# A change to a kernel

A Trainium2 kernel in raw Bass. Each change is traced through the code before it is run; then its result is given, and at the end why.

## The inputs

From the reference program:

~~~python
D_MODEL = 1024
BATCH = 1
SEQ = 512
DEPTH = 2
N_MIXERS = 2
RMS_EPS = 1e-6
LN_EPS = 1e-5
CHUNK = 128
A_WIDTH = 2 * D_MODEL
A_GROUPS = 8
A_GROUP_DIM = A_WIDTH // A_GROUPS
B_WIDTH = 3 * D_MODEL // 2
B_HEADS = 12
B_HEAD_DIM = B_WIDTH // B_HEADS
CONV_WIDTH = 4
RG_C = 8.0
N_A_LAYERS = (DEPTH + 1) // 2
N_B_LAYERS = DEPTH // 2
DEPTH_2 = 1
N_MEM = 256
EPS = 1e-6
FOX_HEADS = 8
FOX_HEAD_DIM = 64
FOX_WIDTH = FOX_HEADS * FOX_HEAD_DIM
Q_BLOCK = 128
GDN_HEADS = 4
GDN_HEAD_DIM = 128
GDN_WIDTH = GDN_HEADS * GDN_HEAD_DIM
CHUNK_2 = 64
MIX_WIDTH = FOX_WIDTH + GDN_WIDTH
IN_PROJ_SIZES = (FOX_WIDTH, FOX_WIDTH, FOX_WIDTH, FOX_HEADS,
                 GDN_WIDTH, GDN_WIDTH, GDN_WIDTH, GDN_WIDTH, GDN_HEADS, GDN_HEADS)
IN_PROJ_WIDTH = sum(IN_PROJ_SIZES)
SPLIT_POINTS = tuple(np.cumsum(IN_PROJ_SIZES)[:-1].tolist())
MEM_HEADS = 4
MEM_HEAD_DIM = D_MODEL // MEM_HEADS
D_FF = 2816
FFN_RESIDUAL_WEIGHT = 0.5
_drawn_inputs = setup_inputs
def setup_inputs(seed=0):
    out = dict(first_inputs(seed))
    for name, value in second_inputs(seed + 1).items():
        if name != "x":
            out[name + "_2"] = value
    return out
def setup_inputs(seed=0):
    import zlib
    import numpy as np
    out = dict(_drawn_inputs(seed))
    spreads = {}
    factors = {'a_ln_w': 3.056,
     'a_ln_b': 7.842,
     'b_gate_a_b': 8.0,
     'b_gate_x_b': 8.0,
     'ffn1_pre_norm_2': 3.209,
     'ffn1_post_norm_2': 4.552,
     'gdn_out_norm_2': 5.106,
     'mix_post_norm_2': 4.205,
     'mem_pre_norm_2': 4.91,
     'mem_kv_norm_2': 3.409,
     'mem_post_norm_2': 17.773,
     'ffn2_pre_norm_2': 87.209,
     'ffn2_post_norm_2': 158.943}
    for name, (base, spread) in spreads.items():
        noise = np.random.default_rng([zlib.crc32(name.encode()), seed]).standard_normal(out[name].shape)
        drawn = base * np.exp(spread * noise) if base else spread * noise
        out[name] = __import__('jax').numpy.asarray(drawn.astype(out[name].dtype))
    for name, factor in factors.items():
        out[name] = (out[name] * factor).astype(out[name].dtype)
    return out
~~~

## The kernel

This version passes the check below. Parts that the changes do not touch are left out, as marked.

~~~python
from contextlib import ExitStack
import numpy as np
import concourse.bass as bass
from concourse import mybir
F32 = mybir.dt.float32
F32R = mybir.dt.float32r
I32 = mybir.dt.int32
ALU = mybir.AluOpType
ACT = mybir.ActivationFunctionType
AX = mybir.AxisListType
P = 128
SEQ = 512
TOK = SEQ // P
D = 1024
KD = D // P
# ... lines 16 to 22 left out
FOXH, FOXD = 8, 64
GH, GD = 4, 128
# ... lines 25 to 29 left out
RMS_EPS = 1e-6
# ... lines 31 to 33 left out
SLOT = (0, 6, 12, 17)
RMAX = 22
# ... lines 36 to 50 left out
        self.name, self.rounds, self.tiles = name, rounds, tiles
        self.units = UNITS[tiles]
        self.base = 0
    def used(self, r, j):
        return 4 * (self.base + r) + j + 1
# ... lines 56 to 63 left out
PH = {ph.name: ph for ph in PHASES}
def number(phases):
    base = 0
    for ph in phases:
        ph.base = base
        base += ph.rounds
        assert ph.rounds % 2 == 0
def rounds(eng, ph, body, step=None, last_apart=False):
    before = step.n if step else 0
    for parity in range(2):
# ... lines 74 to 126 left out
    def due(self, name, value):
        return self(name), value + self.start.get(name, 0)
class Chain:
    def __init__(self, eng, sem):
        self.eng, self.sem, self.at, self.n = eng, sem, 0, 0
    def __call__(self, instruction):
        instruction.then_inc(self.sem, 1)
        self.at = self.at + 1
        self.n += 1
        self.eng.wait_ge(self.sem, self.at)
def first(r):
    return isinstance(r, int) and r == 0
def build(nc, dram, out, phases=PHASES, dump=None):
# ... lines 140 to 142 left out
    with ctx:
# ... lines 144 to 147 left out
        XH = place("x_hi", 16, [KD, SEQ], F32R)
        XL = place("x_lo", 32, [KD, SEQ], F32R)
        F = place("branch_out", 32, [KD, SEQ])
        YAT = 48
        RAW = place("raw_weights", 144, [2, RMAX, P])
        WH = place("weights_hi", 166, [RMAX, P], F32R)
        WL = place("weights_lo", 177, [RMAX, P], F32R)
        T = place("temps", 188, [7, SEQ])
        RB = place("rms_rows", 202, [SEQ])
        IDENT = place("ident", 204, [P])
        ONES = place("ones", 204.5, [P])
        V_ = place("vecs", 205, [NVEC])
        SM = place("small_cols", 206.5, [64])
        SC = place("scratch_cols", 206.75, [128])
# ... lines 162 to 164 left out
        PS = [ctx.enter_context(nc.psum_tensor(f"bank{i}", [P, SEQ], F32))[:, :] for i in range(8)]
        S = Sems(nc, ctx)
        due = S.due
        units_ready, units_used = S("units_ready"), S("units_used")
# ... lines 169 to 202 left out
        def split_unit(pool, ph, r, j, parity):
            n, at = ph.units[j], sum(ph.units[:j])
            hi, lo = WH[:, SLOT[j]:SLOT[j] + n, :], WL[:, SLOT[j]:SLOT[j] + n, :]
            raw = RAW[:, parity, at:at + n, :]
            if not (isinstance(r, int) and ph.base + r == 0):
                wait(pool, units_used, 4 * (ph.base - 1) + j + 1 + 4 * r)
            nc.gpsimd.tensor_scalar(hi, raw, 1.0, 0.0, ALU.mult, ALU.add).then_inc(S("units_hi"), 1)
            pool.wait_ge(*due("units_hi", 4 * ph.base + j + 1 + 4 * r))
            nc.gpsimd.tensor_tensor(lo, raw, hi.bitcast(F32), ALU.subtract).then_inc(units_ready, 1)
        def loaded(pool, ph, parity, pair):
            pool.wait_ge(*due(f"raw{parity}", pair * 16 + (8 * ph.base + 16 * parity)))
        def pool_split(pool):
            for ph in phases:
# ... lines 216 to 224 left out
                elif ph.name == "mix_out":
                    pool_fox_lo(pool)
                    pool_levels(pool)
# ... lines 228 to 233 stand in the diff
                        loaded(pool, ph, parity, pair)
                    for j in range(4):
                        if very_first:
                            pool.wait_ge(*due(f"raw_first{j}", 16))
                        split_unit(pool, ph, r, j, parity)
# ... lines 239 to 244 stand in the diff
                pe.wait_ge(units_ready, ph.used(r, j))
                for t in range(ph.units[j]):
                    if ready:
                        ready(k)
                    wh, wl = WH[:, SLOT[j] + t, :], WL[:, SLOT[j] + t, :]
# ... lines 250 to 254 left out
        def tile_pair(pe, ph, banks, xh, xl, ready):
            for k in range(KD):
                ready(k)
                for i in range(2):
# ... lines 259 to 261 left out
                    wh, wl = WH[:, SLOT[j] + t, :], WL[:, SLOT[j] + t, :]
# ... lines 263 to 268 left out
        def token_tiles(pe, ph, r, parity, banks, xh, xl, ready=None, free=None):
            for j in range(4):
# ... lines 271 to 275 left out
                wl = WL[:, SLOT[j]:SLOT[j] + 4, :].rearrange("p t n -> p (t n)")
# ... lines 277 to 287 left out
        def pe_sum(pe, name, acc, ps, count=KD, ntok=TOK):
# ... lines 289 to 292 left out
        def pe_spread(pe, name, diag, ps, n=SEQ):
            pe.wait_ge(*due(f"{name}_diag", 1))
            nc.tensor.matmul(ps[:, 0:n], ONES[:, :], diag, start=True, stop=True).then_inc(S(f"{name}_rows"), 1)
        def inverse_root(step, out_, x, scratch):
            y, z, w = scratch
            step(nc.vector.tensor_scalar(y.bitcast(I32), x.bitcast(I32), -0.5, float(0x5F3759DF), ALU.mult, ALU.add))
            step(nc.vector.tensor_scalar(w, x, -0.5, None, ALU.mult))
            for i in range(3):
# ... lines 301 to 308 stand in the diff
            dve.wait_ge(*due(f"{name}_sum", 1))
# ... lines 310 to 314 left out
        def dve_diag(dve, step, name, diag, n=TOK, at=0):
# ... lines 316 to 320 left out
        def act_split(act, name, k, parity, src, gain, ready, sq_scales=(None,)):
# ... lines 322 to 344 left out
        def act_rows(act, name, ps, dst, n=SEQ):
# ... lines 346 to 407 left out
            def body(r, parity, pair):
                if parity:
                    for i in range(TOK):
                        dve.wait_ge(*due("a_v_free", pair * 4 + (i + 1)))
                        step(nc.vector.bn_stats(BN[:, i, pair, :], A_V[:, i, bass.ds(pair * SEQ, SEQ)]))
# ... lines 413 to 441 left out
            def body(r, parity, pair):
                wait(act, *due("a_tu", r + 1))
                nc.scalar.activation(T[:, 3, :], T[:, 0, :], ACT.Gelu_apprx_tanh).then_inc(S("a_gu"), 1)
                wait(act, *due("a_tg", r + 1))
                nc.scalar.activation(T[:, 4, :], T[:, 1, :], ACT.Tanh, scale=0.5).then_inc(S("a_th"), 1)
                wait(act, *due("a_y", r + 1))
                nc.scalar.activation(A_YH[:, r, :], T[:, 5, :], ACT.Copy).then_inc(S("a_yh"), 1)
# ... lines 449 to 480 left out
            def body(r, parity, pair):
                bank_free(pe, "a_x", r)
                feature_tile(pe, PO, r, range(4), PS[parity], A_YH, A_YL,
                             (lambda k: pe.wait_ge(*due("a_yl", k + 1))) if first(r) else None)
# ... lines 485 to 492 left out
            def body(r, parity, pair):
                dve.wait_ge(units_used, PO.used(r, 3))
                nc.vector.tensor_tensor(X[:, r, :], PS[parity], X[:, r, :], ALU.add).then_inc(S("a_x"), 1)
                dve_split(dve, "s1", r, parity, X[:, r, :], vec("norm1", r), [(PS[5], ACC)])
# ... lines 497 to 715 left out
            def body(r, parity, pair):
                dve.wait_ge(units_used, PBO.used(r, 3))
                nc.vector.tensor_tensor(X[:, r, :], PS[parity], X[:, r, :], ALU.add).then_inc(S("b_x"), 1)
                dve.wait_ge(*due("b_x", r + 1))
                dve_split(dve, "s2", r, parity, X[:, r, :], NG[:, bass.ds(r, 1)], [(PS[4], ACC), (PS[5], ACC2)])
# ... lines 721 to 737 left out
            def body(r, parity, pair):
                wait(act, *due(f"{f}_tg", r + 1))
                nc.scalar.activation(T[:, 2, :], T[:, 0, :], ACT.Silu).then_inc(S(f"{f}_sg"), 1)
                wait(act, *due(f"{f}_y", r + 1))
                nc.scalar.activation(Y_H[:, r, :], T[:, 3, :], ACT.Copy).then_inc(S(f"{f}_yh"), 1)
# ... lines 743 to 756 left out
        def act_branch_tile(act, n, k, parity, src, to=F):
            nc.scalar.activation(to[:, k, :], src, ACT.Copy).then_inc(S(f"{n}_f"), 1)
            if not (isinstance(k, int) and k < 2):
                wait(act, *due(f"{n}_added", k - 1))
            nc.scalar.activation(T[:, parity, :], src, ACT.Square).then_inc(S(f"{n}_sq"), 1)
# ... lines 762 to 771 left out
        def pe_ffn_down(pe, f, n, after=None):
            ph = PH[f"{f}_down"]
            def body(r, parity, pair):
                if first(r):
                    pe.wait_ge(*due(f"{f}_tu", PH[f"{f}_up"].rounds))
                bank_free(pe, f"{n}_sq", r)
                feature_tile(pe, ph, r, range(4), PS[parity], Y_H, Y_L,
                             (lambda k: pe.wait_ge(*due(f"{f}_yl", k + 1))) if first(r) else None)
                if after and isinstance(r, int):
                    after(r)
            rounds(pe, ph, body)
        def act_ffn_down(act, f, n, after=None):
            ph = PH[f"{f}_down"]
            def body(r, parity, pair):
                wait(act, units_used, ph.used(r, 3))
                act_branch_tile(act, n, r, parity, PS[parity])
                if after and isinstance(r, int):
                    after(r)
            rounds(act, ph, body)
        def dve_ffn_down(dve, step, f, n, after=None):
            def body(r, parity, pair):
                dve_branch_tile(dve, n, r, parity)
                if after and isinstance(r, int) and r < 2:
                    after(r)
# ... lines 796 to 798 left out
        def dve_residual(dve, step, n, k, gain, weight, f, pooled=False):
# ... lines 800 to 821 left out
        def dve_join(dve, step, n, gain, weight, nxt, next_gain, bank, f=F, pooled=False):
# ... lines 823 to 829 left out
        def act_join(act, n, nxt, next_gain, before=None, pooled=False):
# ... lines 831 to 935 left out
        PFV, PFQ, PSM, PGQ, PGZ, PMO = (PH[n] for n in ("fox_v", "fox_qk", "small", "gdn_qkv", "gdn_z", "mix_out"))
# ... lines 937 to 939 left out
        GQKV = place("gdn_qkv_t", YAT + 24, [12, SEQ])
        GZ = place("gdn_z_t", YAT + 48, [GH, SEQ])
        R_ = place("token_rows", YAT + 56, [SEQ])
        COLS = place("token_cols", YAT + 58, [TOK, P])
        ZAT = YAT + 64.0625
        G_XB = [place("gdn_xb_a", YAT + 60, [SEQ + 8]), place("gdn_xb_b", ZAT + 28.5, [SEQ + 8])]
# ... lines 946 to 948 left out
        MASKS = place("masks", ZAT + 24, [8, P])
        CM, INC = MASKS[:, 0, :], MASKS[:, 1, :]
        LEVELS = (1, 2, 4, 8, 16, 32)
        F_ROWS, B_ROWS, G_ROWS, E_ROWS = 0, 32, 64, 96
# ... lines 953 to 957 left out
        def pool_mask(pool, i):
            n = [4 * i]
            def done(instruction):
                n[0] += 1
                instruction.then_inc(S("masks"), 1)
                pool.wait_ge(*due("masks", n[0]))
            def keep(m, op, pattern, base, cm, fill=0.0):
                done(nc.gpsimd.affine_select(out=m, in_=m, compare_op=op, fill=fill, base=base, pattern=pattern, channel_multiplier=cm))
            if i < len(LEVELS):
# ... lines 967 to 969 left out
                keep(v, ALU.is_ge, [[-2 * b, P // (2 * b)], [0, 2 * b]], 0, 1)
# ... lines 971 to 978 stand in the diff
                if first(r):
                    pe.wait_ge(*due("f1_sq", KD))
                    pe.wait_ge(*due("mk", KD))
                token_tiles(pe, PFV, r, parity, PS[2:6], XH, XL, lambda k: pe.wait_ge(*due("s3_lo", k + 1)))
# ... lines 983 to 987 left out
            for r in range(2):
                for j in range(4):
                    k = 4 * r + j
                    pe.wait_ge(units_ready, PSM.used(r, j))
                    wh, wl = WH[:, SLOT[j], :], WL[:, SLOT[j], :]
# ... lines 993 to 1004 left out
        NCONV, NTILES = 3 * GH, 4 * GH
# ... lines 1006 to 1025 stand in the diff
            last.then_inc(units_used, 1)
        def dve_mix_read(dve, t):
            ph, r, i = mix_tile(t)
            dve.wait_ge(units_used, ph.used(r, 2 * i + 1))
# ... lines 1030 to 1040 stand in the diff
            for tap in range(3):
                conv = nc.vector.scalar_tensor_tensor(out=acc, in0=G_XB[t % 2][:, 5 + tap:5 + tap + SEQ], scalar=vec("gconv", NCONV * tap + t), in1=acc, op0=ALU.mult, op1=ALU.add)
# ... lines 1043 to 1046 left out
        def dve_mix_gate(dve, t):
            to, x, name = (GQKV[:, t, :], T[:, 2 + t % 2, :], "g_qkv") if t < NCONV else (GZ[:, t - NCONV, :], T[:, 4 + t % 2, :], "g_zs")
            dve.wait_ge(*due("g_th", t + 1))
            nc.vector.scalar_tensor_tensor(out=to, in0=to, scalar=1.0, in1=x, op0=ALU.add, op1=ALU.mult).then_inc(S(name), 1)
# ... lines 1051 to 1055 left out
        def act_mix_end(act, t):
            if t < NCONV:
                act.wait_ge(*due("g_conv", t + 1))
                nc.scalar.activation(GQKV[:, t, :], T[:, 2 + t % 2, :], ACT.Tanh, scale=0.5).then_inc(S("g_th"), 1)
            else:
                act.wait_ge(*due("g_z", t - NCONV + 1))
                nc.scalar.activation(GZ[:, t - NCONV, :], T[:, 4 + t % 2, :], ACT.Tanh, scale=0.5).then_inc(S("g_th"), 1)
# ... lines 1063 to 1135 left out
        STEPS = FOXH * TOK
        def row_of(pe, at, n, i, ps):
            sel = IDENT[at:at + n, at + i:at + i + 1].to_broadcast([n, P])
# ... lines 1139 to 1145 stand in the diff
                        if h >= 1:
                            pe.wait_ge(*due("fx_rowc", h))
                        row_of(pe, F_ROWS, 8, h, PS[7]).then_inc(S("fx_row"), 1)
# ... lines 1149 to 1153 left out
                if 0 <= j < STEPS:
# ... lines 1155 to 1158 left out
                        last = nc.tensor.transpose(PS[2 + j % 2][:, kt * P:(kt + 1) * P], FP[:, j % 2, kt * P:(kt + 1) * P], IDENT[:, :])
# ... lines 1160 to 1167 stand in the diff
                pe.wait_ge(*due("fx_oc", h // 2))
            half = slice(64 * (h % 2), 64 * (h % 2) + 64)
# ... lines 1170 to 1173 left out
        def dve_fox(dve, step):
# ... lines 1175 to 1177 left out
            for i in range(STEPS + 1):
# ... lines 1179 to 1182 left out
                if i < STEPS:
# ... lines 1184 to 1187 left out
                    if i >= 2:
                        dve.wait_ge(*due("fx_e", i - 1))
                    nc.vector.scalar_tensor_tensor(out=s[:, 0:n], in0=PS[i % 2][:, 0:n], scalar=COLS[:, qt, F_ROWS + h:F_ROWS + h + 1], in1=T[:, h % 2, 0:n], op0=ALU.add, op1=ALU.subtract).then_inc(S("fx_sv"), 1)
                    dve.wait_ge(*due("fx_sv", i + 1))
                    step(nc.vector.tensor_tensor(s[:, n - P:n], s[:, n - P:n], CM, ALU.add))
# ... lines 1193 to 1205 stand in the diff
                ph, r = (PGQ, r) if r < PGQ.rounds else (PGZ, r - PGQ.rounds)
                if j == 0:
                    loaded(pool, ph, r % 2, r // 2)
                split_unit(pool, ph, r, j, r % 2)
            for u in range(4):
                unit(u)
            for i in range(STEPS):
# ... lines 1213 to 1222 stand in the diff
                nc.gpsimd.tensor_tensor(XL[:, m, :], FQ[:, m, :], XH[:, m, :].bitcast(F32), ALU.subtract).then_inc(S("fx_lo"), 1)
        def act_fox(act):
            MXC, SUMC = SC[:, 0:32], SC[:, 32:64]
            for i in range(STEPS + 3):
                h, qt = divmod(i, TOK)
                if i < STEPS:
# ... lines 1229 to 1237 left out
                    nc.scalar.activation(FP[:, i % 2, 0:n], FS[:, i % 2, 0:n], ACT.Exp, bias=MXC[:, i:i + 1], accum_out=SUMC[:, i:i + 1]).then_inc(S("fx_e"), 1)
# ... lines 1239 to 1246 stand in the diff
                    act.wait_ge(*due("fx_t", j + 1))
                    if jh >= 2 and jq == 0:
                        act.wait_ge(*due("fx_o", jh - 1))
                    nc.scalar.activation(FPT[:, jh % 2, 0:jq + 1, jq * P:(jq + 1) * P], PS[2 + j % 2][:, 0:(jq + 1) * P].rearrange("p (k q) -> p k q", q=P), ACT.Copy).then_inc(S("fx_pt"), 1)
# ... lines 1251 to 1269 left out
        GR = place("gdn_g_rows", ZAT, [GH, SEQ])
        GC = place("gdn_level", ZAT, [TOK, SEQ])
        GO = place("gdn_o_t", ZAT, [GH, SEQ])
        EG = place("gdn_exp_g", ZAT + 8, [GH, SEQ])
        GKB = place("gdn_k_beta", ZAT + 16, [GH, SEQ])
# ... lines 1275 to 1277 left out
        NC = SM[:, 32:64]
        CE = COLS[:, :, 104:124].rearrange("p t (a h) -> p t a h", h=GH)
        heads = lambda ap: ap.rearrange("p (h c) -> p h c", h=GH)
# ... lines 1281 to 1303 stand in the diff
            nc.vector.tensor_tensor(
# ... lines 1305 to 1332 stand in the diff
                    pe.wait_ge(*due("g_lt1", p - 1))
# ... lines 1334 to 1339 stand in the diff
                    last = nc.tensor.matmul(PS[2 + p % 2][:, h * P:(h + 1) * P], GQKV[:, 4 + h, tile_of(p)], GQKV[:, h, tile_of(p)], start=True, stop=True)
# ... lines 1341 to 1347 left out
        def dve_turned_k(dve, p):
            dve.wait_ge(*due("g_ktt", p + 1))
# ... lines 1350 to 1410 stand in the diff
                for p in range(TOK):
                    if n == 0:
                        pool.wait_ge(*due("g_lt1", p + 1))
                        if p == 0:
                            pool.wait_ge(*due("g_dec", TOK))
                    else:
                        pool.wait_ge(*due("g_u", (n - 1) * TOK + p + 1))
# ... lines 1418 to 1423 stand in the diff
                        nc.gpsimd.tensor_tensor(GQKV[:, h, :], GQKV[:, h, :], EG[:, h, :], ALU.mult).then_inc(S("g_qe"), 1)
# ... lines 1425 to 1511 left out
        def pe_chunks(pe):
# ... lines 1513 to 1529 left out
            for p in range(TOK):
# ... lines 1531 to 1553 left out
                    last = nc.tensor.matmul(PS[2 + p % 2][:, hh], new[:, hh], GAT[:, p, hh], start=p == 0 and h == 0, stop=h == GH - 1)
# ... lines 1555 to 1562 stand in the diff
                last = nc.tensor.matmul(PS[7][:, 4 * h + p:4 * h + p + 1], T[:, p % 2, tile_of(h)], ONES[:, 0:1], start=True, stop=True)
            last.then_inc(S("go_sums"), 1)
# ... lines 1565 to 1570 stand in the diff
                act.wait_ge(*due("g_w", p + 1))
                nc.scalar.activation(GWN[:, p, :], PS[p % 2], ACT.Copy, scale=-1.0).then_inc(S("g_wn"), 1)
                act.wait_ge(*due("g_uraw", p + 1))
                nc.scalar.activation(GU_[:, p, :], PS[2 + p % 2], ACT.Copy).then_inc(S("g_uu"), 1)
            for p in range(TOK):
                act.wait_ge(*due("c_o", p + 1))
                nc.scalar.activation(GO[:, :, tile_of(p)], heads(PS[2 + p % 2]), ACT.Copy).then_inc(S("c_oc"), 1)
# ... lines 1578 to 1616 left out
                nc.vector.tensor_tensor(XL[:, 4 + h, :], T[:, 4 + h % 2, :], XH[:, 4 + h, :].bitcast(F32), ALU.subtract).then_inc(S("mx_lo"), 1)
        PMV, PMQ, PMEMO = (PH[n] for n in ("mem_v", "mem_q", "mem_o"))
        F2 = place("branch_out_2", YAT, [KD, SEQ])
# ... lines 1620 to 1626 left out
        def pe_branch(pe, ph, n, ready=None):
            def body(r, parity, pair):
                for i in range(2):
                    if not (isinstance(r, int) and r < 2):
                        pe.wait_ge(*due(f"{n}_sq", r * 2 + (i - 3)))
                    feature_tile(pe, ph, r, (2 * i, 2 * i + 1), PS[2 * parity + i], XH, XL, ready if first(r) and i == 0 else None)
            rounds(pe, ph, body)
        def act_branch(act, ph, n, to):
            def body(r, parity, pair):
                for i in range(2):
                    wait(act, units_used, ph.used(r, 2 * i + 1))
                    if not (isinstance(r, int) and r == 0):
                        wait(act, *due(f"{n}_added", r * 2 + (i - 1)))
                    nc.scalar.activation(to[:, r * 2 + i, :], PS[2 * parity + i], ACT.Copy).then_inc(S(f"{n}_f"), 1)
                    nc.scalar.activation(T[:, i, :], PS[2 * parity + i], ACT.Square).then_inc(S(f"{n}_sq"), 1)
            rounds(act, ph, body)
        def dve_branch(dve, ph, n):
# ... lines 1644 to 1660 left out
        def dve_mem_prepare(dve):
            dve.wait_ge(*due("mem_in", 32))
            for k in range(KD):
                dve.wait_ge(*due("m2_hi", k + 1))
                nc.vector.scalar_tensor_tensor(out=MXL[:, k, :], in0=MRAW[:, k, :], scalar=vec("mem_kv", k), in1=MXH[:, k, :].bitcast(F32), op0=ALU.mult, op1=ALU.subtract).then_inc(S("m2_lo"), 1)
        def pe_mem_kv(pe):
            def values(r, parity, pair):
                if first(r):
                    pe.wait_ge(*due("m2_lo", KD))
                def free(i):
                    if not (isinstance(r, int) and r < 2):
                        pe.wait_ge(*due("mv", pair * 2 + (i - 1)))
                token_tiles(pe, PMV, r, parity, PS[4:6], MXH, MXL, None, free)
                if first(r):
# ... lines 1675 to 1803 left out
        def _(pe):
# ... lines 1805 to 1814 left out
            if reached("mix_out"):
# ... lines 1816 to 1818 left out
# ... lines 1819 to 1825 stand in the diff
                pe_branch(pe, PMEMO, "mo", lambda k: pe.wait_ge(*due("ma_lo", k + 1)))
# ... lines 1827 to 1839 left out
        def _(act):
# ... lines 1841 to 1855 left out
            if reached("mix_out"):
# ... lines 1857 to 1859 left out
# ... lines 1860 to 1866 stand in the diff
                act_branch(act, PMEMO, "mo", F2)
# ... lines 1868 to 1875 left out
        def _(dve):
# ... lines 1877 to 1891 left out
            if reached("mix_out"):
# ... lines 1893 to 1895 left out
# ... lines 1896 to 1902 stand in the diff
                dve_branch(dve, PMEMO, "mo")
# ... lines 1904 to 1917 left out
def _cols(w, m):
    k = w.shape[0] // P
# ... lines 1920 to 1925 stand in the diff
# ... lines 1926 to 1929 left out
def layout(i):
# ... lines 1931 to 1943 left out
        both = np.concatenate([i[f"{f}_w_gate_2"][0], i[f"{f}_w_up_2"][0]], 1)
# ... lines 1945 to 1947 left out
    FOX, GDN = FOXH * FOXD, GH * GD
    at = np.cumsum([0, FOX, FOX, FOX, FOXH, GDN, GDN, GDN, GDN, GH, GH])
    part = [w[:, at[n]:at[n + 1]] for n in range(10)]
# ... lines 1951 to 1954 left out
    a["small"] = _cols(small, 0).reshape(P, 2, 4 * P).transpose(1, 0, 2)
# ... lines 1956 to 1962 stand in the diff
    a["mem_q"], a["mem_o"] = _tiles(i["mem_w_q_2"][0], pairs), _tiles(i["mem_w_o_2"][0], pairs)
# ... lines 1964 to 1990 left out
~~~

## The check

Each version is built for the chip and then run in the instruction-level simulator with its race detector on. The run must end, and the outputs must be finite and agree with the reference within bounds. A version can fail by a data race, a semaphore race, a deadlock, NaN or inf, wrong values, a read of memory that it has not written, or a refusal by the build. The simulator fills memory that was never written with NaN and refuses most reads of bytes that still belong to an earlier tile.

## Change 1, to the kernel above

~~~diff
--- before.py
+++ after.py
@@ -228,6 +228,9 @@
                     pool_gates(pool)
                 elif ph.name == "ffn2_up":
                     after_first = lambda: pool_residuals(pool, "mo", "mem_post", 1.0, F2)
+                if ph.name == "mix_out":
+                    pool_mix_out(pool)
+                    continue
                 def body(r, parity, pair, ph=ph, after_first=after_first):
                     very_first = isinstance(r, int) and ph.base + r == 0
                     if not very_first:
@@ -239,6 +242,14 @@
                     if first(r) and after_first:
                         after_first()
                 rounds(pool, ph, body)
+        def pool_mix_out(pool):
+            def body(r, parity, pair):
+                if first(r):
+                    return
+                loaded(pool, PMO, parity, pair)
+                for j in range(4):
+                    split_unit(pool, PMO, r, j, parity)
+            rounds(pool, PMO, body)
         def feature_tile(pe, ph, r, js, ps, xh, xl, ready=None):
             k, last_k = 0, sum(ph.units[j] for j in js) - 1
             for j in js:
@@ -301,8 +312,8 @@
                 step(nc.vector.tensor_tensor(z, y, w, ALU.mult))
                 step(nc.vector.tensor_tensor(z, z, y, ALU.mult))
                 step(nc.vector.scalar_tensor_tensor(out=out_ if i == 2 else y, in0=z, scalar=1.5, in1=y, op0=ALU.add, op1=ALU.mult))
-        def scratch(n):
-            return [PS[7][:, 128:128 + n], SC[:, 0:n], SC[:, 32:32 + n]]
+        def scratch(n, at=0):
+            return [PS[7][:, 128:128 + n], SC[:, at:at + n], SC[:, at + 32:at + 32 + n]]
         def bank_cols(n, i=0):
             return PS[7][:, 224 + 32 * i:224 + 32 * i + n]
         def dve_column(dve, step, name, ps, width, eps, n=TOK, col=None):
@@ -971,8 +982,8 @@
                 keep(v, ALU.is_ge, [[2 * b, P // (2 * b)], [0, 2 * b]], b - 1, -1)
                 keep(v, ALU.is_ge, [[0, P // (2 * b)], [1, 2 * b]], -b, 0)
                 return
-            done(nc.gpsimd.memset(INC, 1.0))
-            keep(INC, ALU.is_ge, [[1, P]], 0, -1)
+            done(nc.gpsimd.memset(INC, 0.0))
+            keep(INC, ALU.is_ge, [[1, P]], 0, -1, fill=-1e30)
         N_MASKS = 4 * len(LEVELS) + 2
         def pe_mix_in(pe):
             def fox_v(r, parity, pair):
@@ -1006,20 +1017,23 @@
         def mix_tile(t):
             r, i = divmod(t, 2)
             return (PGQ, r, i) if t < NCONV else (PGZ, r - NCONV // 2, i)
+        def mix_bank(t):
+            return PS[5 + t % 2] if t < NCONV else PS[5 if t % 2 == 0 else 0]
         def pe_mix_half(pe, t, half):
             ph, r, i = mix_tile(t)
             if half == 0 and t == 0:
                 pe.wait_ge(*due("cols", 1))
-            if half == 0 and t >= 2:
-                if t - 1 <= NCONV:
-                    pe.wait_ge(*due("g_xb", t - 1))
-                else:
-                    pe.wait_ge(*due("g_z", t - 1 - NCONV))
+            if half == 0 and 2 <= t <= NCONV:
+                pe.wait_ge(*due("g_xb", t - 1))
+            elif half == 0 and t == NCONV + 1:
+                pe.wait_ge(*due("fx_sv", STEPS))
+            elif half == 0 and t > NCONV:
+                pe.wait_ge(*due("g_z", t - 1 - NCONV))
             j = 2 * i + half
             pe.wait_ge(units_ready, ph.used(r, j))
             for q in range(4):
                 k = 4 * half + q
-                wh, wl, ps = WH[:, SLOT[j] + q, :], WL[:, SLOT[j] + q, :], PS[5 + t % 2]
+                wh, wl, ps = WH[:, SLOT[j] + q, :], WL[:, SLOT[j] + q, :], mix_bank(t)
                 nc.tensor.matmul(ps, wh, XH[:, k, :], start=k == 0, stop=False)
                 nc.tensor.matmul(ps, wl, XH[:, k, :], start=False, stop=False)
                 last = nc.tensor.matmul(ps, wh, XL[:, k, :], start=False, stop=k == KD - 1)
@@ -1030,11 +1044,11 @@
             if t < NCONV:
                 if t >= 2:
                     dve.wait_ge(*due("g_conv", t - 1))
-                nc.vector.tensor_tensor(G_XB[t % 2][:, 8:8 + SEQ], PS[5 + t % 2], RB[:, :], ALU.mult).then_inc(S("g_xb"), 1)
+                nc.vector.tensor_tensor(G_XB[t % 2][:, 8:8 + SEQ], mix_bank(t), RB[:, :], ALU.mult).then_inc(S("g_xb"), 1)
             else:
                 if t >= NCONV + 2:
                     dve.wait_ge(*due("g_zs", t - NCONV - 1))
-                nc.vector.tensor_tensor(T[:, 4 + t % 2, :], PS[5 + t % 2], RB[:, :], ALU.mult).then_inc(S("g_z"), 1)
+                nc.vector.tensor_tensor(T[:, 4 + t % 2, :], mix_bank(t), RB[:, :], ALU.mult).then_inc(S("g_z"), 1)
         def dve_mix_taps(dve, t):
             dve.wait_ge(*due("g_c0", t + 1))
             acc = T[:, 2 + t % 2, :]
@@ -1139,7 +1153,7 @@
             return nc.tensor.matmul(ps, sel, R_[at:at + n, :], start=True, stop=True)
         def pe_fox(pe):
             pe.wait_ge(*due("fk", PFQ.rounds))
-            for i in range(STEPS + 5):
+            for i in range(STEPS + 2):
                 h, qt = divmod(i, TOK)
                 if i < STEPS:
                     if qt == 0:
@@ -1160,8 +1174,14 @@
                     last.then_inc(S("fx_t"), 1)
                 if i >= 8 and qt == 0:
                     fox_out(pe, h - 2)
-                if i < 2 * NTILES:
+                if i < 2 * NCONV:
                     pe_mix_half(pe, *divmod(i, 2))
+                elif i > 2 * NCONV:
+                    if i <= STEPS:
+                        pe_square_sums(pe, i - 2 * NCONV - 1)
+                    if i >= STEPS:
+                        pe_mix_half(pe, NCONV, i - STEPS)
+            fox_out(pe, FOXH - 1)
         def fox_out(pe, h):
             pe.wait_ge(*due("fx_pt", TOK * (h + 1)))
             if h >= 2 and h % 2 == 0:
@@ -1193,13 +1213,12 @@
                     step(nc.vector.reduce_max(MXC[:, i:i + 1], s[:, 0:n], axis=AX.X))
                     nc.vector.tensor_scalar(MXC[:, i:i + 1], MXC[:, i:i + 1], -1.0, None, ALU.mult).then_inc(S("fx_nm"), 1)
                 t = i // 2
-                if i % 2 == 0 and 0 <= t - 2 < NTILES:
+                if i % 2 == 0 and 0 <= t - 2 < NCONV:
                     dve_mix_gate(dve, t - 2)
-                if i % 2 and t < NTILES:
+                if i % 2 and t < NCONV:
                     dve_mix_read(dve, t)
                 elif i % 2 == 0 and 1 <= t <= NCONV:
                     dve_mix_taps(dve, t - 1)
-            dve_mix_gate(dve, NTILES - 1)
         def pool_fox(pool):
             def unit(u):
                 r, j = divmod(u, 4)
@@ -1213,10 +1232,12 @@
                 n = (i % TOK + 1) * P
                 pool.wait_ge(*due("fx_r", i + 1))
                 nc.gpsimd.tensor_scalar(FP[:, i % 2, 0:n], FP[:, i % 2, 0:n], SC[:, 32 + i:33 + i], None, ALU.mult).then_inc(S("fx_p"), 1)
-                if i + 4 < 2 * NTILES:
+                if i < 2 * NCONV:
                     unit(i + 4)
                 if i % 4 == 3 and i // 4 <= len(LEVELS):
                     pool_mask(pool, i // 4)
+            for u in range(2 * NCONV + 4, 2 * NTILES):
+                unit(u)
         def pool_fox_lo(pool):
             for m in range(FOXH // 2):
                 pool.wait_ge(*due("fx_hi", m + 1))
@@ -1239,8 +1260,10 @@
                 t = i // 2 - 1
                 if i % 2 == 0 and 0 <= t < NCONV:
                     act_mix_start(act, t)
-                elif i % 2 and 0 <= t < NTILES:
+                elif i % 2 and 0 <= t < NCONV:
                     act_mix_end(act, t)
+                if 2 * NCONV <= i < STEPS:
+                    act_square(act, i - 2 * NCONV)
                 j = i - 3
                 if 0 <= j < STEPS:
                     jh, jq = divmod(j, TOK)
@@ -1281,23 +1304,25 @@
         across = lambda col: col.unsqueeze(2).to_broadcast([P, GH, P])
         every = lambda mask: mask.unsqueeze(1).to_broadcast([P, GH, P])
         tile_of = lambda p: slice(p * P, (p + 1) * P)
-        def pe_norms(pe, name, src_ready, count, n_cols):
-            for j in range(count):
-                pe.wait_ge(*due(src_ready, j + 1))
-                for i in range(TOK):
-                    last = nc.tensor.matmul(PS[7][:, 4 * j + i:4 * j + i + 1], T[:, j % 2, tile_of(i)], ONES[:, 0:1], start=True, stop=True)
-                last.then_inc(S(f"{name}_sums"), 1)
-        def pe_spreads(pe, name, count):
-            for j in range(count):
-                pe.wait_ge(*due(f"{name}_diags", j + 1))
-                if j >= 2:
-                    pe.wait_ge(*due(f"{name}_scaled", j - 1))
-                nc.tensor.matmul(PS[4 + j % 2], ONES[:, :], T[:, 2 + j % 2, :], start=True, stop=True).then_inc(S(f"{name}_spread"), 1)
-        def act_squares(act, name, tiles):
-            for j, tile in enumerate(tiles):
-                if j >= 2:
-                    act.wait_ge(*due(f"{name}_sums", j - 1))
-                nc.scalar.activation(T[:, j % 2, :], tile, ACT.Square).then_inc(S(f"{name}_sq"), 1)
+        NORMED = 2 * GH
+        def act_square(act, j):
+            act.wait_ge(*due("g_qkv", j + 1))
+            if j >= 2:
+                act.wait_ge(*due("gl_sums", j - 1))
+            nc.scalar.activation(T[:, 4 + j % 2, :], GQKV[:, j, :], ACT.Square).then_inc(S("gl_sq"), 1)
+        def pe_square_sums(pe, j):
+            pe.wait_ge(*due("gl_sq", j + 1))
+            if j == 0:
+                pe.wait_ge(*due("g_xb", NCONV))
+            for i in range(TOK):
+                last = nc.tensor.matmul(PS[6][:, 4 * j + i:4 * j + i + 1], T[:, 4 + j % 2, tile_of(i)], ONES[:, 0:1], start=True, stop=True)
+            last.then_inc(S("gl_sums"), 1)
+        SPREAD_BANKS = {"gl": (2, 6), "go": (4, 5)}
+        def pe_spread_tile(pe, name, j):
+            pe.wait_ge(*due(f"{name}_diags", j + 1))
+            if j >= 2:
+                pe.wait_ge(*due(f"{name}_scaled", j - 1))
+            nc.tensor.matmul(PS[SPREAD_BANKS[name][j % 2]], ONES[:, :], T[:, 2 + j % 2, :], start=True, stop=True).then_inc(S(f"{name}_spread"), 1)
         def dve_diags(dve, name, cols, j):
             if j >= 2:
                 dve.wait_ge(*due(f"{name}_spread", j - 1))
@@ -1305,28 +1330,52 @@
                 heads(T[:, 2 + j % 2, :]), every(IDENT[:, :]),
                 cols[:, 4 * j:4 * j + 4].unsqueeze(2).to_broadcast([P, TOK, P]), ALU.mult).then_inc(S(f"{name}_diags"), 1)
         def pe_gdn_products(pe):
-            pe.wait_ge(*due("fx_e", STEPS))
-            pe_norms(pe, "gl", "gl_sq", 8, 32)
-            for h in range(GH):
+            def g_row(h):
                 if h >= 2:
                     pe.wait_ge(*due("g_er", h - 1))
-                elif h == 0:
+                row_of(pe, G_ROWS, GH, h, PS[1 + 2 * (h % 2)]).then_inc(S("g_row"), 1)
+            def b_row(h):
+                if h < 2:
+                    pe.wait_ge(*due("g_er", h + 3))
+                else:
+                    pe.wait_ge(*due("g_kb", h - 1))
+                row_of(pe, B_ROWS, GH, h, PS[1 + 2 * (h % 2)]).then_inc(S("g_brow"), 1)
+            z = lambda n, half: pe_mix_half(pe, NCONV + n, half)
+            spread = lambda j: pe_spread_tile(pe, "gl", j)
+            pe.wait_ge(*due("fx_sv", STEPS))
+            g_row(0)
+            g_row(1)
+            z(1, 0)
+            g_row(2)
+            g_row(3)
+            spread(0)
+            spread(1)
+            z(1, 1)
+            spread(2)
+            spread(3)
+            z(2, 0)
+            spread(4)
+            spread(5)
+            z(2, 1)
+            spread(6)
+            spread(7)
+            z(3, 0)
+            b_row(0)
+            b_row(1)
+            z(3, 1)
+            b_row(2)
+            b_row(3)
+            for p in range(TOK):
+                if p == 0:
                     pe.wait_ge(*due("fx_oc", FOXH // 2))
-                row_of(pe, G_ROWS, GH, h, PS[h % 2]).then_inc(S("g_row"), 1)
-            pe_spreads(pe, "gl", 8)
-            for h in range(GH):
-                if h >= 2:
-                    pe.wait_ge(*due("g_kb", h - 1))
-                row_of(pe, B_ROWS, GH, h, PS[2 + h % 2]).then_inc(S("g_brow"), 1)
-            for p in range(TOK):
-                if p < 2:
-                    pe.wait_ge(*due("gl_scaled", 8))
+                elif p == 1:
+                    pe.wait_ge(*due("g_z", 3))
                 else:
                     pe.wait_ge(*due("g_vb", p - 1))
                 for h in range(GH):
                     last = nc.tensor.transpose(PS[4 + p % 2][:, h * P:(h + 1) * P], GQKV[:, 8 + h, tile_of(p)], IDENT[:, :])
                 last.then_inc(S("g_vt"), 1)
-            pe.wait_ge(*due("g_er", GH))
+            pe.wait_ge(*due("g_z", GH))
             pe.wait_ge(*due("g_kb", GH))
             for p in range(TOK):
                 if p >= 2:
@@ -1334,6 +1383,8 @@
                 for h in range(GH):
                     last = nc.tensor.matmul(PS[p % 2][:, h * P:(h + 1) * P], GQKV[:, 4 + h, tile_of(p)], GKB[:, h, tile_of(p)], start=True, stop=True)
                 last.then_inc(S("g_kk"), 1)
+                if p == 0:
+                    pe.wait_ge(*due("gl_scaled", NORMED))
                 if p >= 2:
                     pe.wait_ge(*due("g_at", p - 1))
                 for h in range(GH):
@@ -1350,61 +1401,87 @@
             nc.vector.tensor_tensor(heads(GKE[:, p, :]), heads(PS[6 + p % 2]), across(CE[:, p, 1, :]), ALU.mult).then_inc(S("g_ke"), 1)
             nc.vector.tensor_tensor(heads(GKT[:, p, :]), heads(PS[6 + p % 2]), across(CE[:, p, 2, :]), ALU.mult).then_inc(S("g_kt"), 1)
         def act_gdn_products(act):
-            act.wait_ge(*due("g_qkv", NCONV))
-            act_squares(act, "gl", [GQKV[:, j, :] for j in range(8)])
+            def decay(p):
+                act.wait_ge(*due("g_dec", p + 1))
+                if p >= 2:
+                    act.wait_ge(*due("g_lt1", p - 1))
+                    act.wait_ge(*due("g_at", p - 1))
+                for h in range(GH):
+                    last = nc.scalar.activation(T[:, DEXP[p % 2], tile_of(h)], T[:, DEC[p % 2], tile_of(h)], ACT.Exp, bias=NGC[:, p * GH + h:p * GH + h + 1])
+                last.then_inc(S("g_dexp"), 1)
             nc.scalar.activation(CE[:, :, 0, :], COLS[:, :, G_ROWS:G_ROWS + GH], ACT.Exp).then_inc(S("g_ce"), 1)
             nc.scalar.activation(CE[:, :, 2, :], COLS[:, :, E_ROWS:E_ROWS + GH], ACT.Exp).then_inc(S("g_ce"), 1)
             for h in range(GH):
                 act.wait_ge(*due("g_row", h + 1))
-                nc.scalar.activation(GR[:, h, :], PS[h % 2], ACT.Copy).then_inc(S("g_gr"), 1)
-                nc.scalar.activation(EG[:, h, :], PS[h % 2], ACT.Exp).then_inc(S("g_er"), 1)
+                nc.scalar.activation(GR[:, h, :], PS[1 + 2 * (h % 2)], ACT.Copy).then_inc(S("g_gr"), 1)
+                nc.scalar.activation(EG[:, h, :], PS[1 + 2 * (h % 2)], ACT.Exp).then_inc(S("g_er"), 1)
+            for n in range(3):
+                act_mix_end(act, NCONV + n)
+            decay(0)
+            act_mix_end(act, NCONV + 3)
             act_fox_hi(act)
-            for p in range(TOK):
-                act.wait_ge(*due("g_dec", p + 1))
-                if p >= 2:
-                    act.wait_ge(*due("g_lt1", p - 1))
-                    act.wait_ge(*due("g_at", p - 1))
-                nc.scalar.activation(T[:, DEXP[p % 2], :], T[:, DEC[p % 2], :], ACT.Exp).then_inc(S("g_dexp"), 1)
-        DEC, DEXP = (0, 4), (1, 5)
+            for p in range(1, TOK):
+                decay(p)
+        DEC, DEXP = (0, 3), (1, 2)
+        NGC = SC[:, 64:64 + TOK * GH]
         def dve_gdn_products(dve, step):
-            def decay_exponent(p):
-                for h in range(GH):
-                    last = nc.vector.tensor_scalar(T[:, DEC[p % 2], h * P:(h + 1) * P], GR[:, h, tile_of(p)], COLS[:, p, G_ROWS + h:G_ROWS + h + 1], 0.0, ALU.subtract, ALU.min)
-                last.then_inc(S("g_dec"), 1)
+            def masked_rows(p):
+                if p == 0:
+                    dve.wait_ge(*due("g_gr", GH))
+                elif p == 1:
+                    dve.wait_ge(*due("gl_spread", NORMED))
+                nc.vector.tensor_tensor(heads(T[:, DEC[p % 2], :]), GR[:, :, tile_of(p)], every(INC), ALU.add).then_inc(S("g_dec"), 1)
+            def beta_keys(h):
+                dve.wait_ge(*due("g_brow", h + 1))
+                nc.vector.tensor_tensor(GKB[:, h, :], GQKV[:, 4 + h, :], PS[1 + 2 * (h % 2)], ALU.mult).then_inc(S("g_kb"), 1)
+            z_read = lambda n: dve_mix_read(dve, NCONV + n)
+            z_gate = lambda n: dve_mix_gate(dve, NCONV + n)
             x = PS[7][:, 96:128]
-            dve.wait_ge(*due("gl_sums", 8))
-            step(nc.vector.tensor_scalar(x, PS[7][:, 0:32], 4 * RMS_EPS, None, ALU.add))
-            inverse_root(step, NC, x, scratch(32))
+            dve.wait_ge(*due("gl_sums", NORMED))
+            step(nc.vector.tensor_scalar(x, PS[6][:, 0:32], 4 * RMS_EPS, None, ALU.add))
+            inverse_root(step, NC, x, scratch(32, 64))
             step(nc.vector.tensor_scalar(NC[:, 0:16], NC[:, 0:16], GD ** -0.5, None, ALU.mult))
             dve_diags(dve, "gl", NC, 0)
-            for j in range(8):
-                if j < 7:
+            z_read(0)
+            step(nc.vector.tensor_scalar(NGC.rearrange("p (t h) -> p t h", h=GH), COLS[:, :, G_ROWS:G_ROWS + GH], -1.0, None, ALU.mult))
+            for j in range(NORMED):
+                if j < NORMED - 1:
                     dve_diags(dve, "gl", NC, j + 1)
                 dve.wait_ge(*due("gl_spread", j + 1))
-                nc.vector.tensor_tensor(GQKV[:, j, :], GQKV[:, j, :], PS[4 + j % 2], ALU.mult).then_inc(S("gl_scaled"), 1)
-            dve.wait_ge(*due("gl_scaled", 8))
+                nc.vector.tensor_tensor(GQKV[:, j, :], GQKV[:, j, :], PS[SPREAD_BANKS["gl"][j % 2]], ALU.mult).then_inc(S("gl_scaled"), 1)
+                if j == 1:
+                    z_gate(0)
+                elif j == 2:
+                    z_read(1)
+                elif j == 4:
+                    z_gate(1)
+                elif j == 6:
+                    z_read(2)
+            dve.wait_ge(*due("gl_scaled", NORMED))
             dve.wait_ge(*due("g_ce", 2))
             step(nc.vector.tensor_tensor(CE[:, :, 1, :], CE[:, :, 0, :], COLS[:, :, B_ROWS:B_ROWS + GH], ALU.mult))
-            dve.wait_ge(*due("g_er", GH))
-            decay_exponent(0)
-            for h in range(GH):
-                dve.wait_ge(*due("g_brow", h + 1))
-                nc.vector.tensor_tensor(GKB[:, h, :], GQKV[:, 4 + h, :], PS[2 + h % 2], ALU.mult).then_inc(S("g_kb"), 1)
-            decay_exponent(1)
+            dve.wait_ge(*due("masks", N_MASKS))
+            masked_rows(0)
+            z_gate(2)
+            beta_keys(0)
+            beta_keys(1)
+            z_read(3)
+            masked_rows(1)
+            beta_keys(2)
+            beta_keys(3)
+            z_gate(3)
             for p in range(TOK):
                 dve.wait_ge(*due("g_vt", p + 1))
                 nc.vector.scalar_tensor_tensor(out=heads(GVB[:, p, :]), in0=heads(PS[4 + p % 2]), scalar=0.5, in1=across(COLS[:, p, B_ROWS:B_ROWS + GH]), op0=ALU.mult, op1=ALU.mult).then_inc(S("g_vb"), 1)
-            dve.wait_ge(*due("masks", N_MASKS))
             for p in range(TOK):
                 decay = T[:, DEXP[p % 2], :]
                 dve.wait_ge(*due("g_dexp", p + 1))
-                step(nc.vector.tensor_tensor(heads(decay), heads(decay), every(INC), ALU.mult))
                 dve.wait_ge(*due("g_kk", p + 1))
                 nc.vector.tensor_tensor(GLT[:, p, :], PS[p % 2], decay, ALU.mult).then_inc(S("g_lt1"), 1)
                 dve.wait_ge(*due("g_qk", p + 1))
                 nc.vector.tensor_tensor(GAT[:, p, :], PS[2 + p % 2], decay, ALU.mult).then_inc(S("g_at"), 1)
                 if p + 2 < TOK:
-                    decay_exponent(p + 2)
+                    masked_rows(p + 2)
             dve.wait_ge(*due("fx_lo", FOXH // 2))
         def pool_levels(pool):
             for n, b in enumerate(LEVELS):
@@ -1418,6 +1495,10 @@
                         if n == 1:
                             pool.wait_ge(*due("g_s", p + 1))
                     nc.gpsimd.tensor_tensor(heads(GC[:, p, :]), heads(GLT[:, p, :]), every(MASKS[:, 2 + n, :]), ALU.mult).then_inc(S("g_c"), 1)
+                if n >= 2:
+                    if n == 2:
+                        loaded(pool, PMO, 0, 0)
+                    split_unit(pool, PMO, 0, n - 2, 0)
                 if n == 1:
                     for h in range(GH):
                         pool.wait_ge(*due("g_qk", TOK))
@@ -1555,8 +1636,50 @@
                 last.then_inc(S("c_o"), 1)
                 if p:
                     pe_go_sums(pe, p - 1)
+            pe.wait_ge(*due("fx_lo", FOXH // 2))
+            pe_mix_out_unit(pe, 0, 0)
             pe_go_sums(pe, TOK - 1)
-            pe_spreads(pe, "go", GH)
+            pe_mix_out_unit(pe, 0, 1)
+            pe_spread_tile(pe, "go", 0)
+            pe_spread_tile(pe, "go", 1)
+            pe.wait_ge(*due("c_oc", TOK - 1))
+            pe_mix_out_unit(pe, 0, 2)
+            pe_spread_tile(pe, "go", 2)
+            pe_spread_tile(pe, "go", 3)
+            pe.wait_ge(*due("c_oc", TOK))
+            pe_mix_out_unit(pe, 0, 3)
+        def out_bank(t):
+            return PS[t if t < 6 else t - 6]
+        def pe_mix_out_unit(pe, r, j):
+            t, part = 4 * (r // 2) + j, r % 2
+            pe.wait_ge(units_ready, PMO.used(r, j))
+            for q in range(4):
+                k = 4 * part + q
+                if r == 1 and j == 0:
+                    pe.wait_ge(*due("mx_lo", q + 1))
+                wh, wl, ps = WH[:, SLOT[j] + q, :], WL[:, SLOT[j] + q, :], out_bank(t)
+                nc.tensor.matmul(ps, wh, XH[:, k, :], start=k == 0, stop=False)
+                nc.tensor.matmul(ps, wl, XH[:, k, :], start=False, stop=False)
+                last = nc.tensor.matmul(ps, wh, XL[:, k, :], start=False, stop=k == KD - 1)
+            last.then_inc(units_used, 1)
+        def pe_mix_out(pe):
+            for j in range(4):
+                pe_mix_out_unit(pe, 1, j)
+            for j in range(4):
+                if j < 2:
+                    pe.wait_ge(*due("go_scaled", GH))
+                else:
+                    pe.wait_ge(*due("mx_sq", j - 1))
+                pe_mix_out_unit(pe, 2, j)
+            for j in range(4):
+                pe_mix_out_unit(pe, 3, j)
+        def act_mix_out(act):
+            for t in range(KD):
+                act.wait_ge(units_used, PMO.used(1 + 2 * (t // 4), t % 4))
+                act_branch_tile(act, "mx", t, t % 2, out_bank(t), F2)
+        def dve_mix_out(dve):
+            for t in range(KD):
+                dve_branch_tile(dve, "mx", t, t % 2)
         def pe_go_sums(pe, p):
             pe.wait_ge(*due("go_sq", p + 1))
             for h in range(GH):
@@ -1565,6 +1688,8 @@
         def pool_gates(pool):
             for p in range(TOK):
                 pool.wait_ge(*due("go_sq", p + 1))
+                if p == 0:
+                    pool.wait_ge(*due("g_zs", GH))
                 nc.gpsimd.tensor_tensor(GO[:, :, tile_of(p)], GO[:, :, tile_of(p)], GZ[:, :, tile_of(p)], ALU.mult).then_inc(S("go_gated"), 1)
         def act_chunks(act):
             for p in range(TOK):
@@ -1819,7 +1944,7 @@
                 pe_gdn_products(pe)
                 pe_levels(pe)
                 pe_chunks(pe)
-                pe_branch(pe, PMO, "mx", lambda k: pe.wait_ge(*due("mx_lo", max(k - 3, 1))))
+                pe_mix_out(pe)
             if reached("mem_o"):
                 pe_mem_kv(pe)
                 pe_mem_attention(pe)
@@ -1860,7 +1985,7 @@
                 act_levels(act)
                 act_chunks(act)
                 act_mem_prepare(act)
-                act_branch(act, PMO, "mx", F2)
+                act_mix_out(act)
             if reached("mem_o"):
                 act_mem_kv(act)
                 act_mem_attention(act)
@@ -1896,7 +2021,7 @@
                 dve_levels(dve, step)
                 dve_chunks(dve, step)
                 dve_mem_prepare(dve)
-                dve_branch(dve, PMO, "mx")
+                dve_mix_out(dve)
             if reached("mem_o"):
                 dve_mem_kv(dve, step)
                 dve_mem_attention(dve, step)
@@ -1920,6 +2045,8 @@
     return w[:, m * P:(m + 1) * P].reshape(k, P, P).transpose(1, 0, 2)
 def _tiles(w, order):
     return np.stack([np.concatenate([_cols(w, a), _cols(w, b)], 1).reshape(P, -1) for a, b in order])
+def _halves(w):
+    return np.stack([np.concatenate([_cols(w, m)[:, 4 * part:4 * part + 4] for m in range(at, at + 4)], 1).reshape(P, -1) for at in (0, 4) for part in (0, 1)])
 def _singles(w):
     return np.stack([_cols(w, m).reshape(P, -1) for m in range(w.shape[1] // P)])
 def _moving(w):
@@ -1956,7 +2083,7 @@
     qkv = np.concatenate(part[4:7], 1)
     a["gdn_qkv"] = _tiles(qkv, [(m, m + 1) for m in range(0, 12, 2)])
     a["gdn_z"] = _tiles(part[7], [(0, 1), (2, 3)])
-    a["mix_out"] = _tiles(i["w_out_2"][0], [(m, m + 1) for m in range(0, 8, 2)])
+    a["mix_out"] = _halves(i["w_out_2"][0])
     pairs = [(m, m + 1) for m in range(0, 8, 2)]
     kv = i["mem_w_kv_2"][0]
     a["mem_k"], a["mem_v"] = _tiles(kv[:, :D], pairs), _moving(kv[:, D:])
~~~

### Trace

1. The hunks in order.
 - `pool_split`/`pool_mix_out`: the pool's mix_out rounds; round 0 moves into `pool_levels`.
 - `scratch(n, at)`: scratch columns in SC can be offset.
 - `pool_mask`: INC becomes additive (0 or -1e30).
 - `mix_bank`, `pe_mix_half`, `dve_mix_read`: z tiles 12 and 14 use PS[5], 13 and 15 use PS[0].
 - `pe_fox`, `dve_fox`, `pool_fox`, `act_fox`: z tiles leave the loop, except tile 12 on PE and units 24 to 27 on the pool; squares go to T[4], T[5] and their sums to PS[6].
 - `pe_gdn_products` and its ACT and DVE partners: new interleaving; g and beta rows in PS[1]/PS[3], gl spreads in PS[2]/PS[6], DEC (0,3), DEXP (1,2), NGC at SC[64:80].
 - `pool_levels`, `pe_chunks`, `pe_mix_out`, `act_mix_out`, `dve_mix_out`: the output projection by k halves, in banks 0 to 5 and then 0, 1.
 - `pool_gates`: waits for g_zs.
 - `_halves`: weight order for mix_out.

2. Weight order. `_halves` yields rounds (at 0, part 0), (0, 1), (4, 0), (4, 1), each with four m of four k tiles. `pe_mix_out_unit` uses t = 4*(r//2)+j and k = 4*(r%2)+q. These agree, and the total is 4 x [P, 2048], as with the old pairs.

3. Fox loop with STEPS = 32, NCONV = 12. PE at i = 0..23 does conv halves, at i = 25..32 `pe_square_sums(0..7)`, at i = 32, 33 tile 12. ACT squares j = 0..7 at i = 24..31. PE at i = 25 needs gl_sq 1, which ACT gives at i = 24 after g_qkv 1, long done. The line that sets the PE's transpose lag j is left out; ACT's j = i-3 fits a PE lag of at most 2 with the shorter loop. `fox_out(6)` runs at i = 32 and `fox_out(7)` after the loop.
 Is PS[6] free for the sums? `pe.wait_ge(*due("g_xb", NCONV))` covers tile 11. Tile 12 in PS[5] waits for g_xb 11, which is tile 10's read.

4. Pool units. u = 0..3 come first, u = 4..27 at i < 24, and 28..31 after. Unit 28 needs unit 24 used (PE i = 32); 30 needs `z(1, 0)`; 31 needs `z(1, 1)`. PE needs 28 to 31 only from `z(2, 0)` on. There is no cycle, and units_used rises in the order its consumers count.

5. Does the new product interleaving deadlock? PE: g_row 0, 1, z(1,0), g_row 2, 3 (need g_er 1, 2 from ACT), spreads 0, 1, z(1,1). DVE: diags 0, z_read 0, diags 1, scale 0, diags 2, scale 1, z_gate 0 (g_th 13, from ACT after g_z 1). Middle: z_read(1) at j = 2 needs z(1,1), issued before spread(2); z_read(2) at j = 6 needs z(2,1), issued before spread(6). Last: z_read(3) needs z(3,1), after b_row 0, 1, which need only g_er 3, 4; b_row(2) needs g_kb 1, given before z_read(3). ACT's `decay(0)` needs g_dec 1, which precedes z_gate(2). The order completes.

6. Banks there. PS[3] for g_row(1): `fox_out(7)` waited fx_pt 32, so ACT has read the transposes. PS[1]: fx_sv 32. PS[6] for spread(1): gl_diags follows the DVE's read of the sums. vt in PS[4] waits fx_oc 4, in PS[5] g_z 3; kk in PS[0] waits g_z 4; qk in PS[2] waits gl_scaled 8. All close.

7. T and SC. z_read(0) writes T[4] after gl_sums 8. `masked_rows(1)` writes T[3] after gl_spread 8. `decay(1)` writes T[2] after g_dec 2. NGC overlaps the scratch at 64, but is written after the root through `step`. Masked entries give exp(-1e30 - g) = 0; kept ones have exponent g_i - g_j. The values agree with the old mask, provided g falls along the row as the old `min` allowed.

8. XH reuse: z tiles read all of XH, and `act_fox_hi` overwrites XH[0:4]. It stands after `act_mix_end(act, NCONV + 3)`, which waits g_z 4, itself after tile 15's units_used. Closed; XL follows through fx_hi.

9. Round 0 of mix_out in `pe_chunks`: PS[2] waits c_oc 3, PS[3] waits c_oc 4. PS[0] and PS[1] depend on chunk lines left out. Round 0's `start=k == 0` group stays open until round 1; the go spreads use PS[4], PS[5] and the sums PS[7], so no other start falls in those banks.

10. `pe_mix_out`, rounds 2 and 3: t = 4 in PS[4] and t = 5 in PS[5] after go_scaled; t = 6 in PS[0] after mx_sq 1; t = 7 in PS[1] after mx_sq 2. ACT reads t = 4 after PMO.used(3, 0), in two instructions, Copy to F2 and Square to T[0], the latter behind `mx_added` 3. Reuse inside the phase closes.

11. Who next writes PS[4] and PS[5]? The PE program runs `pe_mix_out(pe)` and then `pe_mem_kv(pe)`. There, `values` issues `token_tiles(pe, PMV, r, parity, PS[4:6], MXH, MXL, None, free)`. Its waits: for first(r), m2_lo KD; `free` does nothing for r < 2. The old mix_out branch used `PS[2 * parity + i]`, banks 0 to 3, so PS[4:6] were not pending then. Now they hold output tiles 4 and 5.
 Does m2_lo order this? `dve_mem_prepare` runs before `dve_mix_out`, so m2_lo 8 says nothing of mx reads. Does units_ready? Pool's mem_v split waits only for units_used (PE's own counts), units_hi (Pool's own) and the raw DMA, as far as printed. PE's own mx_sq waits stop at 2, while the read of tile 4 is mx_sq 5 and of tile 5 mx_sq 6.

12. Could another phase come before `values` and wait? `values` holds the m2_lo wait, which the first reader of MXH/MXL needs, so it appears to be first. The rest of `pe_mem_kv`, and the pool's hooks at the start of mem_v, are left out; only a wait there that covers ACT's reads up to mx_sq 6 would close this. In time, PE has 36 matmuls between the end of tile 4 and the write, so ACT will usually be finished, but nothing printed orders them. The Trainium skill's PSUM page says the hardware does not arbitrate between TensorE and ScalarE on one bank and quadrant, and asks for a semaphore guard by bank.

13. The tail: mx_f, mx_sq and mx_added still total 8; the pool's rounds 1 to 3 follow `pool_gates`, whose g_zs 4 arrives from z_gate(3).

14. Weighing: order, counts, weight layout and the products' banks close. The open place is PS[4] and PS[5]: ACT's reads of output tiles 4 and 5 against the first mem_v matmuls, with no wait between. The forecast is a data race on those banks; doubt remains only over left-out lines.

Verdict before the run: it fails with a data race (chance of passing: 22 in 100).

### Result

The version failed with a data race.

~~~text
PsumBankConflict: PSUM bank conflict (core 0): PE WRITE(bank4) and the earlier Activation READ(bank4) both use PSUM bank 4, partitions 0-31, and nothing orders them: the earlier instruction is Activation instruction #571 and engine PE is only synchronized with Activation instructions through #565.
Prior Instruction I-9387 : ACT Activation wait:S[f1_added]>=11 out=[dt.float32@temps_56_set:[[3584, 128], [1, 512]]] in=[dt.float32@bank4_set:[[512, 128], [1, 512]], 0, 1, 0] func=ActivationFunctionType.Square  update:S[f1_sq]++1
Current Instruction I-6828 :  PE Matmult wait:S[units_ready]>=425 out=[dt.float32@bank4_set:[[512, 128], [1, 512]]] in=[dt.float32r@weights_hi_54_set:[[2816, 128], [1, 512]], dt.float32r@mem_hi_119_set:[[2048, 128], [1, 128]]] start_tensor_calc=True stop_tensor_calc=False tile_size=(128, 128) tile_position=(0, 0) 
~~~

## Trying a fix

Step 11 found this fault. The message's ACT Square, #571, waiting for `f1_added` 11, is output tile 4 reading `bank4`; PE knows ACT only through #565, two tiles short of tile 3, and its Matmult is the first of `values`. The repair must supply a wait on the mix_out reads.

~~~diff
--- before.py
+++ after.py
@@ -1792,4 +1792,5 @@
             def values(r, parity, pair):
                 if first(r):
+                    pe.wait_ge(*due("mx_sq", KD))
                     pe.wait_ge(*due("m2_lo", KD))
                 def free(i):
~~~

`mx_sq` 8 comes after both ACT reads of every output tile, so banks 4 and 5 are free for `values`, and so are banks 0 and 1 with tiles 6 and 7. ACT and DVE run their mix_out parts before their mem_kv parts, so the wait should be met without later PE work. The risks are a left-out dependence in `dve_branch_tile` and a later fault that the stop at bank 4 hid. Chance of passing: 85 in 100.

The patched version passed the check.

The run confirms that a wait on `mx_sq` in `values` orders the two ends of the conflict, and that the ACT and DVE work behind it needs nothing later from PE; the patched version was not run on a chip. It cures the fault but adds more order than banks 4 and 5 need: `mx_sq` 6 covers them. Waiting for 8 gives up the overlap of the first mem_v matmuls with ACT's reads of tiles 6 and 7. The lines that show who next writes banks 0 and 1, which hold tiles 6 and 7, are left out; with a wait for 6, PE would still need to be ordered after the reads behind `mx_sq` 7 and 8 before that write.

## Why change 1 failed

The deciding rule is the one the Trainium skill's PSUM page gives: guard PSUM by bank and quadrant, since a chip does not arbitrate; overlapping accesses would raise `PSUM_COLLISION` and corrupt the read. How often they would overlap on a chip was not measured. Before the change the output projection used banks 0 to 3, so `values` could write `PS[4:6]` without any wait on its reads.

The trace in hindsight. Step 11 decided it and holds. Step 12's count of 36 matmuls holds (three units of 12), but "usually be finished" is a timing guess, not run. The result settles step 12's doubt: no left-out line ordered the pair. Steps 3 (PE's transpose lag), 9 (PS[0] and PS[1]) and 12 rested partly on left-out lines; the patched version's pass shows no fault there under the simulator. The trace named no second fault, and the run showed none.

To carry over. When a phase is moved to other PSUM banks, find the next phase that writes each newly used bank and check that it waits for the last read there, since its old waits were chosen for the old banks.
